# A change to a kernel

A Trainium2 kernel in Tile. Each change is traced through the code before it is run; then its result is given, and at the end why.

## The inputs

From the reference program:

~~~python
D_MODEL = 1024
BATCH = 1
SEQ = 256
DEPTH = 2
GRID_W = 64
CTX_LEN = 256
HEAD_DIM = 64
ROPE_THETA = 10000.0
EPS = 1e-6
N_SUB = 3
N_MOD = 3 * N_SUB
D_FF = 2816
S5_WIDTH = D_MODEL // 2
S5_GROUP = 16
S5_GROUPS = S5_WIDTH // S5_GROUP
S5_STATE = 64
S5_MIN_STEP = 1e-3
S5_MAX_STEP = 1e-1
GA_HEADS = (D_MODEL // 2) // HEAD_DIM
GA_KV = GA_HEADS // 4
AB_IN = S5_WIDTH + (GA_HEADS + 2 * GA_KV) * HEAD_DIM
Q_BLOCK = 128
WIN_HEADS = D_MODEL // HEAD_DIM
WIN_KV = WIN_HEADS // 4
WINDOW = 128
WIN_BLOCK = 128
WIN_IN = (WIN_HEADS + 2 * WIN_KV) * HEAD_DIM
N_EVEN = (DEPTH + 1) // 2
N_ODD = DEPTH // 2
kernel_name = 'hybrid_s5_gqa_swa_macaron_dit'
_drawn_inputs = setup_inputs
def setup_inputs(seed: int = 0) -> dict:
    key = jax.random.key(seed)
    ks = iter(jax.random.split(key, 32))
    f32 = jnp.float32
    def nrm(shape, scale):
        return scale * jax.random.normal(next(ks), shape, f32)
    d = D_MODEL
    g, p, hh = S5_GROUPS, S5_STATE, S5_GROUP
    return {
        'x': nrm((BATCH, SEQ, d), 1.0),
        'c': nrm((BATCH, d), 1.0),
        'ctx': nrm((BATCH, CTX_LEN, d), 1.0),
        'c_ctx': nrm((d,), 1.0),
        'mod_w': nrm((DEPTH, d, N_MOD * d), 0.5 * d ** -0.5),
        'mod_b': nrm((DEPTH, N_MOD * d), 0.01),
        'norm_g': 1.0 + nrm((DEPTH, N_SUB, d), 0.02),
        'ffn_wg': nrm((DEPTH, 2, d, D_FF), d ** -0.5),
        'ffn_wu': nrm((DEPTH, 2, d, D_FF), d ** -0.5),
        'ffn_wd': nrm((DEPTH, 2, D_FF, d), D_FF ** -0.5),
        'w_out': nrm((DEPTH, d, d), d ** -0.5),
        'qk_norm': 1.0 + nrm((DEPTH, 2, HEAD_DIM), 0.02),
        'ab_w_in': nrm((N_EVEN, d, AB_IN), d ** -0.5),
        's5_lam_re': -0.5 + nrm((N_EVEN, 2, g, p), 0.01),
        's5_lam_im': jnp.pi * jnp.arange(p, dtype=f32) + nrm((N_EVEN, 2, g, p), 0.01),
        's5_b_re': nrm((N_EVEN, 2, g, p, hh), (2 * hh) ** -0.5),
        's5_b_im': nrm((N_EVEN, 2, g, p, hh), (2 * hh) ** -0.5),
        's5_c_re': nrm((N_EVEN, 2, g, hh, p), p ** -0.5),
        's5_c_im': nrm((N_EVEN, 2, g, hh, p), p ** -0.5),
        's5_log_step': jax.random.uniform(next(ks), (N_EVEN, 2, g), f32,
                                          math.log(S5_MIN_STEP), math.log(S5_MAX_STEP)),
        's5_d': nrm((N_EVEN, S5_WIDTH), 1.0),
        's5_glu_w': nrm((N_EVEN, 2, S5_WIDTH, S5_WIDTH), S5_WIDTH ** -0.5),
        'win_w_in': nrm((N_ODD, d, WIN_IN), d ** -0.5),
        'win_sink': nrm((N_ODD, WIN_HEADS), 0.5),
    }
def setup_inputs(seed=0):
    import zlib
    import numpy as np
    out = dict(_drawn_inputs(seed))
    spreads = {}
    factors = {'mod_b': 5.682,
     'norm_g': 8.0,
     'qk_norm': 8.0,
     's5_lam_re': 64.0,
     's5_lam_im': 37.736,
     's5_b_re': 51.808,
     's5_b_im': 53.976,
     's5_c_re': 53.112,
     's5_c_im': 55.536,
     's5_log_step': 42.336,
     'win_sink': 8.0}
    for name, (base, spread) in spreads.items():
        noise = np.random.default_rng([zlib.crc32(name.encode()), seed]).standard_normal(out[name].shape)
        drawn = base * np.exp(spread * noise) if base else spread * noise
        out[name] = jnp.asarray(drawn.astype(out[name].dtype))
    for name, factor in factors.items():
        out[name] = (out[name] * factor).astype(out[name].dtype)
    return out
~~~

## The kernel

This version passes the check below. Parts that the changes do not touch are left out, as marked.

~~~python
import math
from contextlib import ExitStack
import numpy as np
import concourse.bass as bass
import concourse.tile as tile
from concourse import mybir
from concourse._compat import with_exitstack
from concourse.masks import make_identity
F32 = mybir.dt.float32
F32R = mybir.dt.float32r
BF16 = mybir.dt.bfloat16
AF = mybir.ActivationFunctionType
OP = mybir.AluOpType
AX = mybir.AxisListType
PSUM = bass.MemoryType.PSUM
DRAM = bass.MemoryType.DRAM
D = 1024
KT = D // 128
NTOK = 512
DFF = 2816
HD = 64
EPS = 1e-6
CTX, LAT = 0, 1
SPAN = [slice(0, 256), slice(256, 512)]
NEG = -1e30
def raw_ap(t, offset, pattern):
    return bass.AP(tensor=t.tensor, offset=t.offset + offset, ap=[list(p) for p in pattern])
@with_exitstack
def hybrid_kernel(ctx: ExitStack, tc: tile.TileContext, x, c, ctx_in, c_ctx, mod_w, mod_b, norm_g, ffn_wg, ffn_wu,
# ... lines 30 to 32 left out
    V, S, G, T = nc.vector, nc.scalar, nc.gpsimd, nc.tensor
    dbg = dbg or {}
    def pool(name, bufs=1, **kw):
        return ctx.enter_context(tc.tile_pool(name=name, bufs=bufs, **kw))
# ... lines 37 to 39 left out
    QL = (1, 2, 2, 2)
    FK = (0, 1, 3, 6)
    MK = (0, 1, 5, 6)
    WK = (0, 1, 4, 6)
    QE = (1, 1, 1, 1)
    LOG = (6,)
    LOG = [(("wkv", 1), ("wq", 0, 0), ("wq", 0, 1), ("wq", 1, 0), ("wq", 1, 1), ("wo1", 0), ("wo1", 1))[i] for i in LOG]
    DM = (5,)
    MB = 1
    AE = (1, 1)
    TN = 1
    TG = 0
    ML = 1
    CN = 1
    PA = (1,)
    WU = 0
    MX = ()
    DP = (0, 0)
    TLS = (3, 3)
    SF = (1, 1)
    SO = 1
    MA = 2
    MW = 2
    AB1 = 6
    WA = 2
    IL = 0
    NW = ((1, 1), (2, 2))
    LD = 3
    KC = 0
    QC = (0, 1, 0, 0)
    WX = 1
    WS = 2
    PG = 1
    WK0 = 7
    XM = ((0, 2), (1, 0))
    RM = {(2, 0): 1, (2, 2): 1, (3, 2): 1, (4, 0): 1}
    FL = (1, 3)
    SPL = (1, 1, 1, 1)
    LT = 0
    GT = 3
    GN = 1
    AH = 26
    KL = ((3, 7), (1, 2), (2, 3), (1, 1))
    TBB = 3
    SB = 1
# ... lines 85 to 92 left out
    dram = pool("dram", space=DRAM)
    def ps(name, tag="mm", shape=(128, 512)):
        return psum.tile(list(shape), F32, name=name, tag=tag, bufs={"mm": 4, "tp": 2, "ms": 2}[tag])
    def tt(name, shape, tag=None, bufs=2, dtype=F32):
        return tmp.tile(list(shape), dtype, name=name, tag=tag or name, bufs=bufs)
    xn, xm = [0], {}
    def xt_(name, shape, dtype=F32, i=None):
        if i is None:
            i = xn[0] = (xn[0] + 1) % 8
        return xw.tile(list(shape), dtype, name=name, tag="x%d" % i)
    ident = const.tile([128, 128], F32, name="ident")
    make_identity(nc, ident)
    ones = const.tile([128, 1], F32, name="ones")
    V.memset(ones, 1.0)
    mhalf = const.tile([128, 1], F32, name="mhalf")
    V.memset(mhalf, -0.5)
    small = {}
    def small_loads():
        rowsA = tt("rowsA", [64, 128], tag="half", bufs=3)
        nc.sync.dma_start(rowsA[0:8], c_ctx.rearrange("(a b) -> a b", b=128))
        nc.scalar.dma_start(rowsA[8:16], c.rearrange("o (a b) -> (o a) b", b=128))
        nc.gpsimd.dma_start(rowsA[16:64], norm_g.rearrange("l s (a b) -> (l s a) b", b=128))
        small["rowsA"] = rowsA
        for l in range(2):
            rowsB = tt("rowsB", [72, 128], tag="hh2", bufs=3)
            nc.scalar.dma_start(rowsB, mod_b[l].rearrange("(a b) -> a b", b=128))
            small["rowsB", l] = rowsB
    colsA = const.tile([128, 64], F32, name="colsA")
    normg = colsA[:, 16:64].rearrange("p (l s k) -> p l s k", l=2, s=3)
    silc = const.tile([128, KT, 32], F32, name="silc")
    V.memset(silc, 0.0)
    one2 = const.tile([128, 2, 32], F32, name="one2")
# ... lines 125 to 127 left out
    modb = const.tile([128, 2, 9, KT], F32, name="modb")
    sel = const.tile([128, 2], F32, name="sel")
# ... lines 130 to 132 left out
    def small_cols():
        pA = ps("pA", "tp")
        T.transpose(pA[:, 0:64], small["rowsA"], ident[0:64, 0:64])
        V.tensor_copy(colsA, pA[:, 0:64])
        S.activation(silc[:, :, 0:2], colsA[:, 0:16].rearrange("p (s k) -> p k s", s=2), AF.Silu)
        for l in range(2):
            pB = ps("pB", "tp")
            T.transpose(pB[:, 0:72], small["rowsB", l], ident[0:72, 0:72])
            V.tensor_copy(modb[:, l], pB[:, 0:72].rearrange("p (j k) -> p j k", j=9))
    m = const.tile([128, 2, 9, KT, 2], F32, name="m")
    xT = resid.tile([128, KT, NTOK], F32, name="xT")
    class Operand:
        def __init__(self, name):
            self.name, self.t = name, [None, None]
            for half in range(2):
                self.renew(half)
        def renew(self, half, dtype=F32R):
            n = "%s%d" % (self.name, half)
            self.t[half] = hpool.tile([128, 2, 4, 256], dtype, name=n, tag=n)
            return self.t[half]
        def __getitem__(self, ix):
            return self.t[ix[2] // 4][ix[:2] + (ix[2] % 4,) + ix[3:]]
    hh, hl = Operand("hh"), Operand("hl")
    def both(p):
        return p.rearrange("p (a b) -> p a b", a=2)
    def tokens(t):
        return t // 2, slice((t % 2) * 128, (t % 2 + 1) * 128)
    bg = []
    lo_q = []
    def tick(hold=False):
        for _ in range(1):
            if not hold:
                flush()
            for _ in range(lo_rate[0]):
                if lo_q:
                    lo_q.pop(0)[1]()
            for g in list(bg):
                if next(g, "end") == "end":
                    bg.remove(g)
    lo_rate = [2]
    calm, calm_n = [], [CN]
    def calm_tick():
        tick()
        for _ in range(calm_n[0]):
            if calm and next(calm[0], "end") == "end":
                calm.pop(0)
    def drain(g):
        n = 0
        for _ in g:
            n += 1
        if g in bg:
            bg.remove(g)
    def split(dst_hi, dst_lo, src, eng=None):
        (S.copy if eng is None else eng.tensor_copy)(dst_hi, src)
        V.tensor_sub(dst_lo, src, dst_hi.bitcast(F32))
    RB = 3
    FIRST = (("abu", 0), ("g", 0, 1, 0), ("g", 1, 0, 0), ("wkv", 0), ("g", 1, 1, 0))
# ... lines 190 to 192 left out
    def fetch():
        while st["fetched"] < len(plan) and st["fetched"] < st["released"] + RB:
            i = st["fetched"]
            kind, key, a, b, srcs = plan[i]
            raw = ring.tile([128, 2048], F32, name="raw", tag="raw", bufs=RB)
            rv = raw[:, 0:a * b].rearrange("p (a b) -> p a b", a=a)
            for dst, src in srcs(rv):
                nc.sync.dma_start(dst, src)
            raws[i] = rv
            st["fetched"] += 1
    def prep(upto):
        while st["prepped"] <= upto and st["prepped"] < st["fetched"]:
# ... lines 205 to 216 left out
            else:
                hi = ring.tile([128, 2048], F32R, name="whi", tag="whi", bufs=2)
                lo = ring.tile([128, 2048], F32R, name="wlo", tag="wlo", bufs=2)
# ... lines 220 to 225 left out
                def lo(eng=G if key in LOG else V, ph=ph, pl_=pl_, src=src, last=j == np_ - 1):
                    lo_part(ph, pl_, src, last, eng)
                if lo_rate[0] == 1:
                    def step(ph=ph, src=src, before=tuple(late)):
                        S.copy(ph, src)
                        for f in before:
                            f()
# ... lines 233 to 242 left out
        def __init__(self, name, a, b, dtype=F32R, i0=None):
            self.n = a // 4
            self.t = [xt_(name, [128, a // 4, b], dtype, 2 * j + (name == "flo") if i0 is None else i0 + j) for j in range(4)]
        def __getitem__(self, ix):
            return self.t[ix[1] // self.n][(ix[0], ix[1] % self.n) + ix[2:]]
    def lo_part(ph, pl_, src, last, eng):
        eng.tensor_sub(pl_, src, ph.bitcast(F32))
        if last:
            st["released"] += 1
            fetch()
    def lo_done(i):
        while lo_q and lo_q[0][0] <= i:
            lo_q.pop(0)[1]()
    def run_mods(n=None):
        while st["cur"] < len(plan) and plan[st["cur"]][0] == "m" and n != 0:
            n = None if n is None else n - 1
            i = st["cur"]
            fetch()
            mod_chunk(plan[i][1], raws.pop(i))
            st["cur"] += 1
            st["released"] += 1
            fetch()
    def ahead():
        i = st["cur"]
        while i < len(plan) and plan[i][0] != "w":
            i += 1
        prep(i)
    def use_raw(key):
        fetch()
        i = next(i for i in raws if plan[i][1] == key)
        return raws.pop(i)
    def done_raw():
        st["released"] += 1
        fetch()
    def use(key, pre=True, mods=True):
        if mods:
            run_mods()
# ... lines 280 to 289 left out
        return prepped.pop(i)
    def w_spec(key, w, r0, nr, c0, ncol):
        plan.append(("w", key, nr, ncol, lambda rv: [
            (rv, w[r0:r0 + nr * 128, c0:c0 + ncol].rearrange("(k p) n -> p k n", p=128))]))
    def m_spec(l, j, ch):
        plan.append(("m", (l, j, ch), 2, 1024, lambda rv: [
            (rv, mod_w[l, ch * 256:(ch + 1) * 256, j * D:(j + 1) * D].rearrange("(k p) n -> p k n", p=128))]))
    def m0_spec(j, cb):
        plan.append(("m", (0, j, -1 - cb), 8, 256, lambda rv: [
            (rv, mod_w[0, :, j * D + cb * 256:j * D + (cb + 1) * 256].rearrange("(k p) n -> p k n", p=128))]))
    def spread(specs, mods):
        ml = [(l, j, ch) for l, j in mods for ch in range(4)]
        n = len(specs)
        done = 0
        for i, sp in enumerate(specs):
            w_spec(*sp)
            want = max(min(i + 1, 4), (len(ml) * (i + 1) + n - 1) // n)
            while done < min(want, len(ml)):
                m_spec(*ml[done])
                done += 1
    FG = ((0, 6), (6, 6), (12, 6), (18, 4))
    def ffn_specs(l, i):
# ... lines 312 to 323 left out
        return o
    def mm3(o, lhs, rhs, start, stop):
        T.matmul(o, lhs[0], rhs[0], start=start, stop=False)
        T.matmul(o, lhs[0], rhs[1], start=False, stop=False)
        T.matmul(o, lhs[1], rhs[0], start=False, stop=stop)
    mod_ps, mod_done = {}, set()
    def mod_finish(l, j, kt, pm, tag="sm"):
        sm = tt("sm", [128, 256], tag=tag, bufs=1 if tag == "sm" else 3)
        V.tensor_copy(sm, pm[:, 0:256])
        pending.append(lambda: mod_finish2(l, j, kt, sm, pm))
    pending = []
    def flush():
        while pending:
            pending.pop(0)()
# ... lines 338 to 387 left out
        def load(i):
            if i < len(items):
                j, c0, k = items[i]
                raw[i] = alloc("mraw", i)
                nc.sync.dma_start(raw[i], mod_w[l, k * 128:(k + 1) * 128, j * D + c0 * width:j * D + (c0 + 1) * width])
# ... lines 393 to 416 left out
    def mod_alloc(hid):
        return lambda name, i: hid.tile([128, 1024], F32, name=name, tag=name, bufs={"mraw": 3, "ma": 2}[name])
    acc, sq_late = {}, {}
    def sq_part(d, s_):
        if s_ in sq_late:
            G.tensor_add(acc[s_], acc[s_], sq_late.pop(s_))
        if d == 0:
            acc[s_] = tt("acc%d" % s_, [128, 256], bufs=1)
            S.activation(acc[s_], xT[:, d, SPAN[s_]], AF.Square)
            return
        sq = tt("sq", [128, 256], tag="half", bufs=3)
        S.activation(sq, xT[:, d, SPAN[s_]], AF.Square)
        sq_late[s_] = sq
# ... lines 430 to 445 left out
        G.tensor_tensor(rr, rs, mhalf.to_broadcast([128, 2]), op=OP.pow)
# ... lines 447 to 450 left out
        sl = SPAN[s_]
# ... lines 452 to 471 left out
        def __init__(self, l, s, streams=(CTX, LAT), wait=NW, lag=1):
            self.k = {s_: -1 for s_ in streams}
            self.g = {s_: self.run(l, s, s_, wait[s_], lag) for s_ in streams}
        def run(self, l, s, s_, wait, lag):
            for k in norm_gen(l, s, s_, wait, lag):
                if k is not None:
                    self.k[s_] = k
                yield
        def start(self, s_):
            bg.append(self.g[s_])
        def need(self, s_, k):
            while self.k[s_] < k:
                next(self.g[s_])
            if k == KT - 1 and self.g[s_] in bg:
                bg.remove(self.g[s_])
        def need_both(self, k):
            for s_ in (CTX, LAT):
                next(self.g[s_])
            for s_ in (CTX, LAT):
                self.need(s_, k)
    def residual(d, psrc, l, j, s_):
        if (l, j, d) not in mod_done:
            flush()
        assert (l, j, d) in mod_done
        sl = SPAN[s_]
        V.scalar_tensor_tensor(xT[:, d, sl], psrc, m[:, l, j, d, s_:s_ + 1], xT[:, d, sl], op0=OP.mult, op1=OP.add)
    def hidden_post(hid, pg, pu, w):
        sg = tt("sg", [128, 512], tag="full", bufs=3)[:, 0:w]
        S.activation(sg, pg, AF.Silu)
        def rest(pu=pu):
            hm = tt("hm", [128, 512], tag="h", bufs=2)[:, 0:w]
            V.tensor_mul(hm, sg, pu)
            a = hid.tile([128, w], F32R, name="ahi", tag="ahi", bufs=7)
            b = hid.tile([128, w], F32R, name="alo", tag="alo", bufs=7)
            split(a, b, hm)
            return a, b
        return rest
    def ffn(l, i, nm, hid, nxt, whole=False):
        mj = 2 if i == 0 else 8
        halves = (None,) if whole else (CTX, LAT)
# ... lines 512 to 597 left out
                    def part(e, f):
                        es = slice(e * 128, (e + 1) * 128)
                        mm3(pds[e], (cd[0][:, f, es], cd[1][:, f, es]), hidden[f], f == 0, f == n - 1)
# ... lines 601 to 623 left out
                def part(s_, d, fs):
                    cd = cds[d // 4]
                    es = slice((d % 4) * 128, (d % 4 + 1) * 128)
                    if (s_, d) not in pds:
                        pds[s_, d] = ps("pd")
                    for f in fs:
                        mm3(pds[s_, d][:, 0:256], (cd[0][:, f, es], cd[1][:, f, es]),
                            (hidden[f][0][:, SPAN[s_]], hidden[f][1][:, SPAN[s_]]), f == 0, f == n - 1)
# ... lines 632 to 644 left out
    def ffn_last(l, i, nm, hid, gB, xo):
        NP = DFF // 256
# ... lines 647 to 700 left out
    gains = const.tile([128, 2, 2, 64], F32, name="gains")
    rp = const.tile([128, 2, 64], F32, name="rp")
    ropeC = const.tile([128, 2, 2, 64], F32, name="ropeC")
    ropeS = const.tile([128, 2, 2, 64], F32, name="ropeS")
    def attn_loads():
        nc.gpsimd.dma_start(gains, raw_ap(qk_norm, 0, [[0, 128], [1, 256]]).rearrange("p (l z d) -> p l z d", l=2, z=2))
        nc.gpsimd.dma_start(sinkb[:, 0], raw_ap(win_sink, 0, [[0, 128], [1, 16]]))
        nc.gpsimd.dma_start(rp, rope.rearrange("(t p) z -> p t z", p=128))
    def rope_tables(l):
        for z in range(2):
            for hf in range(2):
                hs = slice(hf * 32, hf * 32 + 32)
                ho = slice(32 - hf * 32, 64 - hf * 32)
                G.tensor_mul(ropeC[:, z, :, hs], rp[:, :, 0:32], gains[:, l, z, None, hs].to_broadcast([128, 2, 32]))
                G.tensor_mul(ropeS[:, z, :, hs], rp[:, :, 32:64], gains[:, l, z, None, ho].to_broadcast([128, 2, 32]))
            G.tensor_scalar(ropeS[:, z, :, 0:32], ropeS[:, z, :, 0:32], -1.0, None, op0=OP.mult)
    masks = const.tile([128, 3, 128], BF16, name="masks")
    sinkb = const.tile([128, 2, 16], F32, name="sinkb")
    def win_masks():
        mf = tt("mf", [128, 2, 128], tag="half", bufs=3)
        G.memset(mf, 0.0)
        G.affine_select(mf[:, 0], mf[:, 0], pattern=[[-1, 128]], base=0, channel_multiplier=1,
                        compare_op=OP.is_ge, fill=NEG)
        G.affine_select(mf[:, 1], mf[:, 1], pattern=[[1, 128]], base=0, channel_multiplier=-1,
                        compare_op=OP.is_ge, fill=NEG)
        G.tensor_copy(masks[:, 0:2], mf)
        G.tensor_copy(masks[:, 2], ident)
        G.tensor_scalar(sinkb[:, 1], sinkb[:, 0], -1.0, None, op0=OP.mult)
    scr = const.tile([128, 1], F32, name="scr")
    def warm(f):
        S.activation(scr, ones, f)
# ... lines 732 to 751 left out
    def q_gen(ap, psrc, l, t, qT, h0, tok, rq, lag=1, eng=V, wait=1, ce=V):
# ... lines 753 to 759 left out
        for i0 in (0, 4):
            hl = ap.tile([128, 4, 2, 64], F32R, name="qhl", tag="qhl", bufs=2) if l == 0 else xt_("qhl", [128, 4, 2, 64], F32R)
# ... lines 762 to 772 left out
    def k_gen(ap, psrc, nh, l, t, kTh, kTl, tok, lag=(1, 1)):
# ... lines 774 to 776 left out
        G.tensor_tensor(r, ss, mhalf.to_broadcast([128, nh]), op=OP.pow)
# ... lines 778 to 781 left out
        if l:
            kt_ = ap.tile([128, 2, 2, 4, 64], F32R, name="khl", tag="pts%d" % (tok.start // 128))
# ... lines 784 to 800 left out
    def attention(ap, units, qT, rq, kTh, kTl, v, dst, pt_slots, mask=None, sinkb=None):
# ... lines 802 to 804 left out
        def scores(u, kvl):
# ... lines 806 to 813 left out
            for i in range(2):
# ... lines 815 to 817 left out
                if msk is not None:
                    T.matmul(sc[:, msk[1] * 128:(msk[1] + 1) * 128], mask[:, 2], mask[:, msk[0]], start=False, stop=False)
                T.matmul(sc[:, 0:nk], qT[:, h, qcol], kTl[:, kv, 0:nk], start=False, stop=True)
                V.tensor_reduce(mx[:, i:i + 1], sc[:, 0:nk], axis=AX.X, op=OP.max)
                scs.append(sc)
            state[u, kvl] = [scs, mx, None]
        def softmax(u, kvl, prev):
            if (u, kvl) in state:
                qcol, kvp, hg0, nkb, msk = units[u]
                nk = nkb * 128
                scs, mx, _ = state[u, kvl]
                hs = slice((kvp * 2 + kvl) * 4 + hg0, (kvp * 2 + kvl) * 4 + hg0 + 2)
                rqu = rq[:, qcol.start // 128]
                V.tensor_mul(mx[:, 2:4], mx[:, 0:2], rqu[:, 1, hs])
                if sinkb is not None:
                    V.tensor_tensor(mx[:, 2:4], mx[:, 2:4], sinkb[:, 1, hs], op=OP.min)
                    G.tensor_add(mx[:, 4:6], mx[:, 2:4], sinkb[:, 0, hs])
                sm = tt("smx", [128, 8], bufs=3)
                P = []
                for i in range(2):
                    p = xt_("P", [128, 512])
                    S.activation(p[:, 0:nk], scs[i][:, 0:nk], AF.Exp, bias=mx[:, 2 + i:3 + i],
                                 scale=rqu[:, 0, hs.start + i:hs.start + i + 1],
                                 accum_out=sm[:, i:i + 1])
                    P.append(p)
# ... lines 843 to 856 left out
        def transposes(u, kvl):
            P, sm = state[u, kvl]
            nkb = units[u][3]
            pts = pt_slots[pt_n[0] % len(pt_slots)]
            pt_n[0] += 1
            for i in range(2):
                pt = ps("ppt", "tp")
                for kb in range(nkb):
                    T.transpose(pt[:, kb * 128:(kb + 1) * 128], P[i][:, kb * 128:(kb + 1) * 128], ident)
                S.copy(pts[:, 0:nkb, i * 128:(i + 1) * 128], pt[:, 0:nkb * 128].rearrange("p (b q) -> p b q", b=nkb))
            state[u, kvl] = pts
        def values(u):
            qcol, kvp, hg0, nkb, msk = units[u]
            po = ps("po", "ms")
            for kb in range(nkb):
                for kvl in range(2):
                    kv = kvp * 2 + kvl
                    T.matmul(po[kvl * 64:kvl * 64 + 64, 0:256], v[:, kb, kv * 64:kv * 64 + 64], state[u, kvl][:, kb, :],
                             start=kb == 0, stop=kb == nkb - 1, tile_position=(0, kvl * 64))
            for i in range(2):
                hi, lo = dst(u, i)
                V.tensor_copy(hi, po[:, i * 128:(i + 1) * 128])
                V.tensor_sub(lo, po[:, i * 128:(i + 1) * 128], hi.bitcast(F32))
# ... lines 880 to 891 left out
                softmax(*(subs[c_] if c_ < n else (-1, 0)), subs[c_ - 1] if c_ else None)
            if s_ >= TL + 2 and (s_ - TL) % 2 == 0:
                values(subs[s_ - TL - 2][0])
            tick()
        values(subs[n - 1][0])
    at_d = dram.tile([4, 128, 2, 1024], F32, name="at_d")
    me_d = dram.tile([4, 128, 2, 2, 2, 3, 128], F32, name="me_d")
    tab_d = dram.tile([2, 128, 2, 1024], F32, name="tab_d")
    tp_d = dram.tile([240, 512], F32, name="tp_d")
    u_d = dram.tile([512, 512], F32, name="u_d")
    def me_ap(blk, z):
        return me_d[blk // 2][:, blk % 2].rearrange("p e b z n -> p (e b) z n")[:, :, z, :]
    rho8 = const.tile([128, 32], F32, name="rho8")
    def s5_prep(pp):
        xi = {"CT0": 0, "CT1": 1, "ks0": 2, "ks1": 3, "Et0": 4, "Et1": 5}
        na = [0]
        def pt_(name, shape, tag=None, bufs=1):
            tag = tag or name
            if tag == "ats":
                na[0] += 1
                return xt_(name, shape, F32, 6 + na[0] % 2)
            if tag in xi:
                return xt_(name, shape, F32, xi[tag])
            return pp.tile(list(shape), F32, name=name, tag=tag, bufs=bufs)
        E = G
        def cmul(orr, oi, ar, ai, br, bi, t, e=None, t2=None, e2=None):
            e = e or E
            t2, e2 = t if t2 is None else t2, e2 or e
            e.tensor_mul(orr, ar, br)
            e.tensor_mul(t, ai, bi)
            e.tensor_sub(orr, orr, t)
            e2.tensor_mul(oi, ar, bi)
            e2.tensor_mul(t2, ai, br)
            e2.tensor_add(oi, oi, t2)
        dma = nc.sync.dma_start
        late = []
        def out_dma(dst, src):
            late.append((dst, src))
        def flush_dma():
            while late:
                dma(*late.pop(0))
# ... lines 933 to 962 left out
        W = [128, 96]
# ... lines 964 to 971 left out
        G.tensor_tensor(er, ee.to_broadcast(W), xr, op=OP.pow)
# ... lines 973 to 987 left out
        MAGIC = 12582912.0
# ... lines 989 to 1056 left out
        def load_b(r):
            btt = pt_("bt", [128, 2, 16, 16], tag="CB0")
            for z, src in enumerate((b_re, b_im)):
                dma(btt[:, z], raw_ap(src, r * 32768, [[16, 128], [2048, 16], [1, 16]]))
            return btt[:, 0], btt[:, 1]
        def load_c(r):
            crs = []
            for z, src in enumerate((c_re, c_im)):
                cr = pt_("cr%d" % z, [128, 4, 2, 64], tag="Et%d" % z)
                for dup in range(2):
                    dma(cr[:, :, dup, :], raw_ap(src, r * 32768, [[64, 128], [8192, 4], [1, 64]]))
                crs.append(cr)
            return crs
# ... lines 1070 to 1096 left out
        X, Y = pwr[:, :, st], pwi[:, :, st]
# ... lines 1098 to 1102 left out
        KS = []
# ... lines 1104 to 1107 left out
        LAG = 2
        for r in range(2):
# ... lines 1110 to 1114 left out
            CT = [pt_("CT%d" % z, [128, 512]) for z in range(2)]
# ... lines 1116 to 1122 left out
            CB = [pt_("CB%d" % z, [128, 16, 32]) for z in range(2)]
# ... lines 1124 to 1133 left out
            for blk in range(8 + LAG):
                flush_dma()
                if blk < 8:
                    q0 = blk * 2
                    sh4 = [128, 2, 8, 16]
                    A = [pt_("A%d" % z, sh4, bufs=LAG + 1) for z in range(2)]
                    As[blk] = A
                    ta = pt_("ta", sh4)
                    pa = [p[:, ksl, r * 16 + q0:r * 16 + q0 + 2].rearrange("p k q -> p q k")[:, :, :, None].to_broadcast(sh4)
                          for p in (pwr, pwi)]
                    ba = [b_[:, q0:q0 + 2, None, :].to_broadcast(sh4) for b_ in bb]
                    cmul(A[0], A[1], ba[0], ba[1], pa[0], pa[1], ta, G, pt_("te", sh4), V)
                    g0 = blk * 4
                    sh4 = [128, 4, 8, 16]
                    Et = pt_("Et", sh4, tag="Et%d" % (blk % 2))
                    te = pt_("te", sh4)
                    cv = [CT[z][:, g0 * 16:(g0 + 4) * 16].rearrange("p (g h) -> p g h", h=16)[:, :, None, :].to_broadcast(sh4)
                          for z in range(2)]
                    xv = [p[:, kse, r * 32 + g0:r * 32 + g0 + 4].rearrange("p k g -> p g k")[:, :, :, None].to_broadcast(sh4)
                          for p in (X, Y)]
                    V.tensor_mul(Et, cv[0], xv[0])
                    V.tensor_mul(te, cv[1], xv[1])
                    V.tensor_add(Et, Et, te)
                    out_dma(me_ap(blk, 1 + r), Et.rearrange("p g j h -> p g (j h)"))
                if blk >= LAG:
                    q0, Ap = (blk - LAG) * 2, As.pop(blk - LAG)
                    pat = ps("pat", "tp")
                    for i in range(2):
                        for z in range(2):
                            Az = Ap[z][:, i].rearrange("p k h -> p (k h)")
# ... lines 1164 to 1168 left out
                for _ in range(TN):
                    next(tg, None)
                if r == 0 and blk == 7:
                    flush_dma()
                    crs = load_c(1)
# ... lines 1174 to 1184 left out
        if DM:
            calm.append(mod_gen(0, DM, lambda name, i: pt_(name, [128, 512], tag="ats" if name == "mraw" else
                                                           ("CB0", "CB1", "pwr", "pwi")[i], bufs=2 if name == "mraw" else 1), 512))
        sh = pt_("shf", [16, 512], tag="te")
# ... lines 1189 to 1202 left out
        mts = {}
        def mt_load(qd):
            mts[qd] = [pt_("mj%d" % z, [128, 4, 128], tag=("CT%d", "Et%d")[qd % 2] % z) for z in range(2)]
            for z in range(2):
                dma(mts[qd][z], raw_ap(tp_d[:, :], 64 * z * 512 + qd * 128, [[512, 128], [16 * 512, 4], [1, 128]]))
        for qd in range(2):
            mt_load(qd)
        for qd in range(4):
            yield
            yield
            Mg = pt_("Mg", [128, 8, 8, 16], tag="m4")
            for z in range(2):
                G.tensor_copy(Mg[:, :, slice(7 - 4 * z, 3 - 4 * z if z == 0 else None, -1)],
                              mts[qd][z].rearrange("p j (g h) -> p g j h", h=16))
            for hf in range(2):
                G.dma_start(me_ap(qd * 2 + hf, 0), Mg[:, 4 * hf:4 * hf + 4].rearrange("p g j h -> p g (j h)"))
            yield
            if qd < 2:
                mt_load(qd + 2)
        flush_dma()
    def ab_specs():
        w = ab_w_in[0]
# ... lines 1225 to 1230 left out
        for sp in o:
            w_spec(*sp)
        def at_spec(qd):
            plan.append(("s", ("at", qd), 2, 1024, lambda rv: [(rv, at_d[qd])]))
        def me_spec(i):
            plan.append(("s", ("me", i), 12, 128, lambda rv: [
                (rv.rearrange("p (f g) n -> p f (g n)", f=2),
                 me_d[i // 2][:, :, i % 2].rearrange("p f b z n -> p f (b z n)"))]))
        def mx_spec(ch):
            plan.append(("s", ("mx", ch), 8, 256, lambda rv: [
                (rv, mod_w[0, :, 7 * D + ch * 256:7 * D + (ch + 1) * 256].rearrange("(k p) n -> p k n", p=128))]))
        uses = [(S5_TICKS[2 * qd], 3, at_spec, qd) for qd in range(4)]
        uses += [(S5_TICKS[2 * (i // 2) + 1] + S5_LAG[3] + S5_OUT[i // 2] + i % 2, 1, me_spec, i) for i in range(8)]
        uses += [(t, 2, mx_spec, ch) for ch, t in enumerate(MX)]
        for _, _, f, i in sorted(uses, key=lambda u: u[:2]):
            f(i)
        def wo_spec(kh, ch):
            def srcs(rv, cs_=slice(ch * 512, (ch + 1) * 512)):
                if kh == 0:
                    return [(rv, w_out[0, 0:512, cs_].rearrange("(k p) n -> p k n", p=128))]
                return [(rv[64 * kvl:64 * kvl + 64],
                         w_out[0, 512 + 256 * kvl:768 + 256 * kvl, cs_].rearrange("(k p) n -> p k n", p=64))
                        for kvl in range(2)]
            plan.append(("w", ("wo0", kh, ch), 4, 512, srcs))
        wo_spec(1, 0)
        def glu_srcs(z):
            return lambda rv: [(rv[64 * qe:64 * qe + 64, 2 * qp:2 * qp + 2],
                                glu_w[0, z, 256 * qp + 128 * qe:256 * qp + 128 * qe + 128].rearrange("(a f) n -> f a n", a=2))
                               for qp in range(2) for qe in range(2)]
        for z in range(2):
            plan.append(("w", ("glu", z), 4, 512, glu_srcs(z)))
        wo_spec(0, 0)
        wo_spec(1, 1)
        wo_spec(0, 1)
    def mixer_ab(nm, ap, nxt):
        U = ap.tile([128, 32, 64], F32, name="U", tag="U")
# ... lines 1267 to 1269 left out
        for s_ in (CTX, LAT):
            sl = SPAN[s_]
            for cp in range(2):
                if cp == len(cws):
                    cws.append(use(("abu", 1), pre=False))
                for k in range(KT):
                    nm.need(s_, k)
                    for f in range(2):
                        mm3(pus[cp * 2 + f][:, sl], (cws[cp][0][:, k, fsl[f]], cws[cp][1][:, k, fsl[f]]),
                            (hh[:, s_, k], hl[:, s_, k]), k == 0, k == KT - 1)
                    if s_ == CTX and cp == 0 and k in MK:
# ... lines 1281 to 1292 left out
        def u_load(cp):
            for j in range(8):
                nc.sync.dma_start(U[16 * j:16 * j + 16, 16 * cp:16 * cp + 16],
                                  raw_ap(u_d[:, :], cp * 131072 + j * 64, [[512, 16], [8192, 16], [1, 64]]))
        def s5_tab(n):
            qd, r = divmod(n, 2)
            tb = ap.tile([128, 2, 4, 64], F32, name="tbl", tag="tbl", bufs=TBB)
            nc.sync.dma_start(tb, tab_d[r][:, :, qd * 256:(qd + 1) * 256].rearrange("p z (q c) -> p z q c", q=4))
            return tb
        def s5_pe(n, at):
            qd, r = divmod(n, 2)
            psS = ps("psS", "ms", (128, 2, 4, 64))
            for q in range(4):
                for z in range(2):
                    for a in range(2):
                        T.matmul(psS[64 * a:64 * a + 64, z, q, :], at[:, r].rearrange("p (q z a n) -> p q z a n", q=4, z=2, a=2)[:, q, z, a],
                                 U[:, (qd * 4 + q) * 2 + a, :], start=True, stop=True, tile_position=(0, 64 * a))
            sb = ap.tile([128, 2, 4, 64], F32, name="Ssb", tag="Ssb", bufs=SB)
            S.copy(sb, psS)
            return sb
        def s5t(name, bufs=1):
            return ap.tile([128, 4, 64], F32, name=name, tag=name, bufs=bufs)
        s5 = {"tb": {}, "sb": {}, "uu": {}, "H": {}, "py": {}}
        def scan_order(t):
            return t.rearrange("p q (s c) -> p q s c", s=2)
        def chunk_order(t, r):
            t = t.rearrange("p q (s c) -> p q s c", s=2)
            return t[:, :, :, ::-1] if r else t
        def s5_rotate(n, z):
            r = n % 2
            sb, tb = s5["sb"][n], s5["tb"][n]
            co, si = tb[:, 0], tb[:, 1]
            if z == 0:
                s5["uu"][n] = ap.tile([128, 2, 4, 64], F32, name="uu", tag="uu", bufs=2)
            u_ = s5["uu"][n][:, z]
            t2 = tt("t2", [128, 4, 64], tag="sm", bufs=1)
            G.tensor_mul(scan_order(u_), chunk_order(sb[:, z], r), scan_order(co))
            G.tensor_mul(scan_order(t2), chunk_order(sb[:, 1 - z], r), scan_order(si))
            (G.tensor_sub if z else G.tensor_add)(u_, u_, t2)
            if z:
                s5["sb"].pop(n)
                qd = n // 2
                G.tensor_copy(rhoT[:, :, 1:64], rho8[:, r * 16 + qd * 4:r * 16 + qd * 4 + 4, None].to_broadcast([128, 4, 63]))
        def s5_scan(n, z):
            uu = s5["uu"][n]
            tb = s5["tb"][n]
            co, si = tb[:, 0], tb[:, 1]
            if z == 0:
                for i in range(2):
                    u_ = uu[:, i].rearrange("p q c -> p (q c)")
                    V.tensor_tensor_scan(u_, rhoT.rearrange("p q c -> p (q c)"), u_, 0.0, op0=OP.mult, op1=OP.add)
                s5["H"][n] = Hs[n % 4]
            H = s5["H"][n]
            if n % 2 == 0:
                outs = [(slice(1, 64), slice(0, 63))]
            else:
                outs = [(slice(30, None, -1), slice(0, 31)), (slice(63, 31, -1), slice(31, 63))]
            x0, x1, op = (uu[:, 0], uu[:, 1], V.tensor_sub) if z == 0 else (uu[:, 1], uu[:, 0], V.tensor_add)
            pr_, t4 = tt("pr", [128, 4, 64], tag="half", bufs=3), tt("t4", [128, 4, 64], tag="hh2", bufs=3)
            V.tensor_mul(pr_, x0, co)
            V.tensor_mul(t4, x1, si)
            for a in range(2):
                hs = slice(64 * a, 64 * a + 64)
                for o_, i_ in outs:
                    op(H[64 * z:64 * z + 64, :, a, o_], pr_[hs, :, i_], t4[hs, :, i_])
            if z:
                s5["uu"].pop(n)
                s5["tb"].pop(n)
        def s5_half(qd, e):
            if e == 0:
                s5["py"][qd] = ps("py", "ms")
            py = s5["py"][qd]
            wt = use_raw(("me", qd * 2 + e)).rearrange("p (g z) n -> p g z n", z=3)
            for b in range(2):
                sl = slice((2 * e + b) * 128, (2 * e + b + 1) * 128)
                for z in range(3):
                    for hf in range(2):
                        gg_ = hf * 4 + e * 2 + b
                        lhs = s5["H"][2 * qd + z - 1][:, gg_ // 2, gg_ % 2] if z else U[:, qd * 8 + gg_]
                        T.matmul(py[64 * hf:64 * hf + 64, sl], lhs, wt[:, hf * 2 + b, z], start=z == 0, stop=z == 2,
                                 tile_position=(0, 64 * hf))
            done_raw()
        def s5_store(qd):
            qp, qe = divmod(qd, 2)
            if qe == 0:
                tg_ = ("qhl", "tbl")[qp]
                s5["yt", qp] = [ap.tile([128, 4, 2, 64], F32, name="yt", tag=tg_, bufs=(2, TBB)[qp]) for _ in range(2)]
            py = s5["py"].pop(qd).rearrange("p (s j h) -> p s j h", s=4, j=8)
            for jh in range(2):
                S.copy(s5["yt", qp][jh][:, :, qe].rearrange("p j (s h) -> p s j h", h=16), py[:, :, 4 * jh:4 * jh + 4])
        def s5_unit(n):
            if n % 2 == 0:
                s5["at"] = use_raw(("at", n // 2))
            s5["sb"][n] = s5_pe(n, s5["at"])
            if n % 2:
                done_raw()
        def gelu(qp, jh):
            pt = ps("pyt", "tp")
            for j in range(4):
                T.transpose(pt[:, j * 128:(j + 1) * 128], s5["yt", qp][jh][:, j].rearrange("p q f -> p (q f)"), ident)
            g = tt("ge", [128, 2, 256], tag="full", bufs=3)
            S.activation(g.rearrange("p a (j c) -> p a j c", j=4), pt.rearrange("p (j a c) -> p a j c", j=4, a=2),
                         AF.Gelu_apprx_tanh)
            if (qp, jh) == (0, 0):
                hh.renew(0), hl.renew(0)
            hi, lo = (z.t[0][:, jh, 2 * qp:2 * qp + 2] for z in (hh, hl))
            split(hi, lo, g, V if jh else None)
        events = {}
        def at_tick(t, f, *a):
            events.setdefault(t, []).append(lambda: f(*a))
        TU = S5_TICKS
        o_ = S5_LAG
        for q in range(4):
            t1 = TU[2 * q + 1] + S5_OUT[q]
            at_tick(t1 + o_[3], s5_half, q, 0)
            at_tick(t1 + o_[3] + 1, s5_half, q, 1)
            at_tick(t1 + o_[3] + 2, s5_store, q)
        for n in range(8):
            for z in range(2):
                at_tick(TU[n] + o_[1 + z], s5_scan, n, z)
        for n in range(8):
            for z in range(2):
                at_tick(TU[n] + 1 + z * o_[0], s5_rotate, n, z)
        for n in range(8):
            at_tick(TU[n], s5_unit, n)
        for n in range(8):
            at_tick(max(0, TU[n] - 2), lambda n: s5["tb"].update({n: s5_tab(n)}), n)
        def mod_raw(ch):
            mod_chunk((0, 7, -1 - ch), use_raw(("mx", ch)))
            done_raw()
        for ch, t in enumerate(MX):
            at_tick(t, mod_raw, ch)
        at_tick(AH, ahead)
        tg = TU[7] + o_[3] + GT
        for k in range(4):
            at_tick(tg + k // GN, gelu, k // 2, k % 2)
        def s5_gen():
            for t in range(max(events) + 1):
                for f in events.get(t, []):
                    f()
                yield
        Hs = [ap.tile([128, 4, 2, 64], F32, name="H%d" % i) for i in range(4)]
        for i in range(4):
            G.memset(Hs[i][:, :, :, (0, 31)[i % 2]:(1, 32)[i % 2]], 0.0)
        rhoT = ap.tile([128, 4, 64], F32, name="rhoT")
        G.memset(rhoT[:, :, 0:1], 0.0)
        u_load(0)
        kTh = ap.tile([128, 2, 512], F32R, name="kTh")
        kTl = ap.tile([128, 2, 512], F32R, name="kTl")
        v = ap.tile([128, 4, 128], F32, name="v")
        qT = ap.tile([128, 8, 512], F32R, name="qT", tag="big")
# ... lines 1444 to 1457 left out
        rq = ap.tile([128, 4, 2, 8], F32, name="rq")
# ... lines 1459 to 1474 left out
        attention(ap, units, qT, rq, kTh, kTl, v,
                  lambda u, i: tuple(z[:, u // 4, 4 + units[u][2] + i, tokens(u // 2)[1]] for z in (hh, hl)),
                  [z[:, s_] for z in (hh.renew(0, F32), hl.renew(0, F32)) for s_ in (CTX, LAT)])
        gc = ap.tile([128, 2, 2, 4, 256], F32R, name="gc", tag="big")
        def cat(z, s_, k):
            return (hh, hl)[z][:, s_, k] if k >= 4 else gc[:, z, s_, k]
        def wo(pd, cw, c0, k, s_, first, last):
            mm3(both(pd) if s_ is None else pd, [w[:, k % 4, c0:c0 + 128] for w in cw],
                [cat(z, slice(None) if s_ is None else s_, k) for z in range(2)], first, last)
        wA = use(("wo0", 1, 0))
        pds = [ps("pwo") for _ in range(4)]
        for d in range(4):
            for k in range(4, 8):
                wo(pds[d], wA, d * 128, k, None, k == 4, False)
            tick()
        drain(sg_)
# ... lines 1491 to 1528 left out
        def finish(d, pd, s_):
            residual(d, pd, 0, 5, s_)
            sq_part(d, s_)
            tick()
# ... lines 1533 to 1548 left out
    def win_specs():
# ... lines 1550 to 1552 left out
        for hf in range(2):
            for i in range(2):
                w_spec(("wq", hf, i), w, 512 * i, 4, hf * 512, 512)
        for dp in range(4):
            def srcs(rv, cs_=slice(dp * 256, (dp + 1) * 256)):
                r = []
                for kvp in range(2):
                    for kvl in range(2):
                        r0 = kvp * 512 + kvl * 256
                        r.append((rv[64 * kvl:64 * kvl + 64, kvp * 4:kvp * 4 + 4, :],
                                  w_out[1, r0:r0 + 256, cs_].rearrange("(k p) n -> p k n", p=64)))
                return r
            plan.append(("w", ("wo1", dp), KT, 256, srcs))
    def mixer_win(nm, ap, nxt):
        kTh = ap.tile([128, 4, 512], F32R, name="kTh1")
        kTl = ap.tile([128, 4, 512], F32R, name="kTl1")
        v = ap.tile([128, 4, 256], F32, name="v1")
        qT = ap.tile([128, 16, 256], F32R, name="qT1")
        rq = ap.tile([128, 2, 2, 16], F32, name="rq1")
# ... lines 1572 to 1593 left out
        for hf in range(2):
# ... lines 1595 to 1613 left out
        attention(ap, units, qT, rq, kTh, kTl, v,
                  lambda u, i: tuple(z[:, LAT, units[u][1] * 4 + units[u][2] + i, units[u][0]] for z in (hh, hl)),
                  [ap.tile([128, 4, 256], F32, name="pts%d" % i) for i in range(4)], mask=masks, sinkb=sinkb)
# ... lines 1617 to 1628 left out
        def xo_part(half):
            for t in range(2):
                for k in range(4):
                    T.transpose(pxs[half * 2 + t][:, k * 128:(k + 1) * 128],
                                xT[:, half * 4 + k, 256 + t * 128:256 + (t + 1) * 128], ident)
# ... lines 1634 to 1642 left out
    def dump(name):
        if name in dbg:
            nc.sync.dma_start(dbg[name], xT)
# ... lines 1646 to 1661 left out
    NP = DFF // 256
# ... lines 1663 to 1670 left out
    for t in range(4):
        xnat.append(ring.tile([128, 2048], F32, name="xnat", tag="whi" if t < 2 else "wlo", bufs=2))
# ... lines 1673 to 1694 left out
    with tc.tile_pool(name="hid", bufs=1) as hid, tc.tile_pool(name="prep", bufs=1) as pp:
# ... lines 1696 to 1709 left out
        def nxt():
            drain(pg_)
            for g in calm:
                drain(g)
            calm.clear()
            calm_n[0] = 1
            return Norm(0, 1)
        nm = ffn(0, 0, nm, hid, nxt, whole=True)
    with tc.tile_pool(name="mix0", bufs=1) as ap:
        nm = mixer_ab(nm, ap, Norm(0, 2))
    dump("x1")
    with tc.tile_pool(name="hid2", bufs=1) as hid:
        def nxt(s_, tables=None):
            assert not calm
            if tables is not None:
                rope_tables(tables)
            return Norm(1, s_)
# ... lines 1727 to 1730 left out
    with tc.tile_pool(name="mix1", bufs=1) as ap:
        nm, pxs = mixer_win(nm, ap, lambda: Norm(1, 2, (LAT,), wait={LAT: (0, 1)}))
    dump("x4")
    with tc.tile_pool(name="hid3", bufs=1) as hid:
        gB = hid.tile([128, 1024], F32, name="gB")
        xo = hid.tile([128, 2, 1024], F32, name="xo")
# ... lines 1737 to 1751 left out
_INS = ['x', 'c', 'ctx', 'c_ctx', 'mod_w', 'mod_b', 'norm_g', 'ffn_wg', 'ffn_wu', 'ffn_wd', 'w_out', 'qk_norm', 'ab_w_in',
        's5_lam_re', 's5_lam_im', 's5_b_re', 's5_b_im', 's5_c_re', 's5_c_im', 's5_log_step', 's5_d', 's5_glu_w',
        'win_w_in', 'win_sink']
_OUTS = [((1, 256, 1024), 'float32')]
def _rope_table():
    t = np.arange(256)
    inv = np.float32(10000.0) ** (-np.arange(16, dtype=np.float32) / np.float32(16))
    ang = np.concatenate([(t // 64).astype(np.float32)[:, None] * inv, (t % 64).astype(np.float32)[:, None] * inv], axis=1)
    return np.concatenate([np.cos(ang), np.sin(ang)], axis=1).astype(np.float32)
def kernel(**inputs):
# ... lines 1762 to 1766 left out
    for name, a in given:
        a = np.ascontiguousarray(a)
        arrays[f"in_{name}_dram"] = a
        args.append(nc.dram_tensor(f"in_{name}_dram", a.shape, mybir.dt.from_np(a.dtype), kind="ExternalInput").ap())
    for i, (shape, dtype) in enumerate(_OUTS):
        args.append(nc.dram_tensor(f"out_{i}_dram", shape, mybir.dt.from_np(np.dtype(dtype)), kind="ExternalOutput").ap())
# ... lines 1773 to 1777 left out
~~~

## The check

Each version is built for the chip and then run in the instruction-level simulator with its race detector on. The run must end, and the outputs must be finite and agree with the reference within bounds. A version can fail by a data race, a semaphore race, a deadlock, NaN or inf, wrong values, a read of memory that it has not written, or a refusal by the build. The simulator fills memory that was never written with NaN and refuses most reads of bytes that still belong to an earlier tile. Tile gives a tile its slot at its first write; tiles of one tag take their slots in the order in which the code first writes them, while other ready work may be reordered; a deadlock over slots is found when the kernel is built.

## Change 1, to the kernel above

~~~diff
--- before.py
+++ after.py
@@ -895,12 +895,15 @@
             tick()
         values(subs[n - 1][0])
     at_d = dram.tile([4, 128, 2, 1024], F32, name="at_d")
-    me_d = dram.tile([4, 128, 2, 2, 2, 3, 128], F32, name="me_d")
+    mu_d = dram.tile([4, 128, 2, 2, 2, 128], F32, name="mu_d")
+    mh_d = dram.tile([4, 2, 2, 64, 2, 2, 2, 128], F32, name="mh_d")
     tab_d = dram.tile([2, 128, 2, 1024], F32, name="tab_d")
     tp_d = dram.tile([240, 512], F32, name="tp_d")
     u_d = dram.tile([512, 512], F32, name="u_d")
-    def me_ap(blk, z):
-        return me_d[blk // 2][:, blk % 2].rearrange("p e b z n -> p (e b) z n")[:, :, z, :]
+    def mu_ap(blk):
+        return mu_d[blk // 2][:, blk % 2].rearrange("p e b n -> p (e b) n")
+    def mh_ap(blk, r, z):
+        return mh_d[blk // 2][:, :, :, blk % 2, r, z].rearrange("e b p n -> p (e b) n")
     rho8 = const.tile([128, 32], F32, name="rho8")
     def s5_prep(pp):
         xi = {"CT0": 0, "CT1": 1, "ks0": 2, "ks1": 3, "Et0": 4, "Et1": 5}
@@ -1154,7 +1157,8 @@
                     V.tensor_mul(Et, cv[0], xv[0])
                     V.tensor_mul(te, cv[1], xv[1])
                     V.tensor_add(Et, Et, te)
-                    out_dma(me_ap(blk, 1 + r), Et.rearrange("p g j h -> p g (j h)"))
+                    for z in range(2):
+                        out_dma(mh_ap(blk, r, z), Et[64 * z:64 * z + 64].rearrange("p g j h -> p g (j h)"))
                 if blk >= LAG:
                     q0, Ap = (blk - LAG) * 2, As.pop(blk - LAG)
                     pat = ps("pat", "tp")
@@ -1215,7 +1219,7 @@
                 G.tensor_copy(Mg[:, :, slice(7 - 4 * z, 3 - 4 * z if z == 0 else None, -1)],
                               mts[qd][z].rearrange("p j (g h) -> p g j h", h=16))
             for hf in range(2):
-                G.dma_start(me_ap(qd * 2 + hf, 0), Mg[:, 4 * hf:4 * hf + 4].rearrange("p g j h -> p g (j h)"))
+                G.dma_start(mu_ap(qd * 2 + hf), Mg[:, 4 * hf:4 * hf + 4].rearrange("p g j h -> p g (j h)"))
             yield
             if qd < 2:
                 mt_load(qd + 2)
@@ -1234,8 +1238,10 @@
             plan.append(("s", ("at", qd), 2, 1024, lambda rv: [(rv, at_d[qd])]))
         def me_spec(i):
             plan.append(("s", ("me", i), 12, 128, lambda rv: [
-                (rv.rearrange("p (f g) n -> p f (g n)", f=2),
-                 me_d[i // 2][:, :, i % 2].rearrange("p f b z n -> p f (b z n)"))]))
+                (rv[:, 0:8].rearrange("p g n -> p (g n)"),
+                 mh_d[i // 2][i % 2].rearrange("b p f r z n -> (b p) (f r z n)")),
+                (rv[:, 8:12].rearrange("p (f b) n -> p f (b n)", f=2),
+                 mu_d[i // 2][:, :, i % 2].rearrange("p f b n -> p f (b n)"))]))
         def mx_spec(ch):
             plan.append(("s", ("mx", ch), 8, 256, lambda rv: [
                 (rv, mod_w[0, :, 7 * D + ch * 256:7 * D + (ch + 1) * 256].rearrange("(k p) n -> p k n", p=128))]))
@@ -1254,9 +1260,10 @@
             plan.append(("w", ("wo0", kh, ch), 4, 512, srcs))
         wo_spec(1, 0)
         def glu_srcs(z):
-            return lambda rv: [(rv[64 * qe:64 * qe + 64, 2 * qp:2 * qp + 2],
-                                glu_w[0, z, 256 * qp + 128 * qe:256 * qp + 128 * qe + 128].rearrange("(a f) n -> f a n", a=2))
-                               for qp in range(2) for qe in range(2)]
+            return lambda rv: [(rv[p0:p0 + 16, 2 * qp:2 * qp + 2],
+                                glu_w[0, z, r0:r0 + 32].rearrange("(a h) n -> h a n", a=2))
+                               for qp in range(2) for qe in range(2) for s in range(4)
+                               for p0, r0 in [(64 * qe + 16 * s, 256 * qp + 128 * qe + 32 * s)]]
         for z in range(2):
             plan.append(("w", ("glu", z), 4, 512, glu_srcs(z)))
         wo_spec(0, 0)
@@ -1351,10 +1358,8 @@
             pr_, t4 = tt("pr", [128, 4, 64], tag="half", bufs=3), tt("t4", [128, 4, 64], tag="hh2", bufs=3)
             V.tensor_mul(pr_, x0, co)
             V.tensor_mul(t4, x1, si)
-            for a in range(2):
-                hs = slice(64 * a, 64 * a + 64)
-                for o_, i_ in outs:
-                    op(H[64 * z:64 * z + 64, :, a, o_], pr_[hs, :, i_], t4[hs, :, i_])
+            for o_, i_ in outs:
+                op(H[:, z, :, o_], pr_[:, :, i_], t4[:, :, i_])
             if z:
                 s5["uu"].pop(n)
                 s5["tb"].pop(n)
@@ -1362,15 +1367,19 @@
             if e == 0:
                 s5["py"][qd] = ps("py", "ms")
             py = s5["py"][qd]
-            wt = use_raw(("me", qd * 2 + e)).rearrange("p (g z) n -> p g z n", z=3)
-            for b in range(2):
-                sl = slice((2 * e + b) * 128, (2 * e + b + 1) * 128)
-                for z in range(3):
-                    for hf in range(2):
-                        gg_ = hf * 4 + e * 2 + b
-                        lhs = s5["H"][2 * qd + z - 1][:, gg_ // 2, gg_ % 2] if z else U[:, qd * 8 + gg_]
-                        T.matmul(py[64 * hf:64 * hf + 64, sl], lhs, wt[:, hf * 2 + b, z], start=z == 0, stop=z == 2,
-                                 tile_position=(0, 64 * hf))
+            wt = use_raw(("me", qd * 2 + e))
+            wh = wt[:, 0:8].rearrange("p (f r z) n -> p f r z n", f=2, r=2)
+            for hf in range(2):
+                out = [py[64 * b:64 * b + 64, (2 * hf + e) * 128:(2 * hf + e + 1) * 128] for b in range(2)]
+                for b in range(2):
+                    T.matmul(out[b], U[:, qd * 8 + hf * 4 + e * 2 + b], wt[:, 8 + hf * 2 + b], start=True, stop=False,
+                             tile_position=(0, 64 * b))
+                for r in range(2):
+                    for z in range(2):
+                        for b in range(2):
+                            bs = slice(64 * b, 64 * b + 64)
+                            T.matmul(out[b], s5["H"][2 * qd + r][bs, z, hf * 2 + e], wh[bs, hf, r, z], start=False,
+                                     stop=r == z == 1, tile_position=(64 * b, 64 * b))
             done_raw()
         def s5_store(qd):
             qp, qe = divmod(qd, 2)
@@ -1431,7 +1440,7 @@
                 for f in events.get(t, []):
                     f()
                 yield
-        Hs = [ap.tile([128, 4, 2, 64], F32, name="H%d" % i) for i in range(4)]
+        Hs = [ap.tile([128, 2, 4, 64], F32, name="H%d" % i) for i in range(4)]
         for i in range(4):
             G.memset(Hs[i][:, :, :, (0, 31)[i % 2]:(1, 32)[i % 2]], 0.0)
         rhoT = ap.tile([128, 4, 64], F32, name="rhoT")
~~~

### Trace

1. The diff, in order.
 - `me_d` becomes `mu_d` [4,128,2,2,2,128] and `mh_d` [4,2,2,64,2,2,2,128], both DRAM; `me_ap` becomes `mu_ap` and `mh_ap`.
 - In `s5_prep` the `Et` store becomes two late DMAs, one per 64-partition half.
 - The `Mg` store goes to `mu_ap`.
 - `me_spec` fills one `raw` tile with two DMAs: columns 0:8 from `mh_d`, 8:12 from `mu_d`.
 - `glu_srcs` loads 16 pieces of 16 partitions in place of 4 of 64.
 - `s5_scan` writes `H[:, z, :, o_]` over all 128 partitions.
 - `s5_half` swaps the roles of `hf` and `b` in `py` (tag "ms") and uses row tiles at 0 and 64.
 - `Hs` is shaped [128,2,4,64] instead of [128,4,2,64].

2. DRAM writes. `mu_ap(blk)` picks `mu_d[blk//2][:, blk%2]`, dims p e b n, viewed [128,4,128]. The source `Mg[:, 4*hf:4*hf+4]` is also [128,4,128]. Trips qd=0,hf=0; qd=1,hf=1; qd=3,hf=1 give blk 0, 3, 7, so all of `mu_d` is written.
 `mh_ap(blk, r, z)` leaves e b p n after the three integer indices, with f = blk%2. In elements, p has stride 1024, b 65536 and e 131072, so (e b) merges and the view is [64,4,128]. `Et[64*z:64*z+64]` flattened is [64,4,128]. With 8 blocks, 2 directions and 2 halves, all of `mh_d` is written.

3. Is partition half z of `Et` really the real/imaginary component? Previously `H[64 * z:64 * z + 64, ...]` was contracted with the full 128 rows of `Et`, so row 64z+p of the weight belonged to component z, state p. The new stores keep that meaning.

4. Could the delayed stores outlive `Et`? `Et` alternates x4 and x5 by `blk % 2`. The entry queued at blk 0 is issued by `flush_dma()` at the start of blk 1, before blk 2 writes the same tag. Blk 7 is flushed at `r == 0 and blk == 7` before `load_c(1)`, which reuses the Et tags, or at the top of trip 8. The inner `for z` binds a name whose printed later uses are loops of their own. `while late` empties both entries. No stale source remains.

5. Reads by `me_spec`. For i=0: qd 0, e 0. `mh_d[0][0]` has b p f r z n; (b p) merges since 64·1024 is b's stride, giving [128,1024] for `rv[:, 0:8]`, also 8·128. Partition 64b+p therefore holds state p of group parity b.
 `mu_d[0][:, :, 0]` gives p f (b n) = [128,2,256] against `rv[:, 8:12]` as [128,2,256]. For i=7 the indices are 3 and 1, in range. The 12·128 = 1536 columns fit the 2048-column tile. The plan order and keys are unchanged; both DRAM tensors are Tile tiles, so these reads depend on the stores as reads of `me_d` did. Every column of the slice is covered.

6. Scan. The S5 matmul writes `psS[64 * a:64 * a + 64, z, q, :]`, so `uu`, `pr_` and `t4` have partition 64a+p, free (q, c). The new result is at partition 64a+p, index (z, q, c): destination and inputs are [128,4,63] for even n, and [128,4,31] then [128,4,32] for odd n. All three operands start at partition 0 of SBUF, so the different-quadrant hazard of VectorE described in the Trainium skill (VectorE page) does not arise; the old form had it for a≠z only on output.
 Zero columns: the memset covers index 0 for even H and 31 for odd H over all z and q. Odd slices write 30..0 and 63..32, leaving 31 zero. Every column of H is written before a matmul reads it.

7. Does the contraction pick the right group? Group gg = hf·4 + e·2 + b. The old lookup was q = gg//2 = 2hf+e, a = gg%2 = b. The new lhs is `H[2*qd + r][bs, z, hf*2+e]`: the same q, and b through its partitions. For e=1, hf=1, b=1: q=3, a=1, gg=7, and U index qd·8+7. The weight `wh[bs, hf, r, z]` is f=hf, parity b, state p. Summing z over 64 rows each replaces one 128-row product. H index 2qd+r equals the old 2qd+z−1.

8. PSUM accumulation. `py` is one 2 KiB bank. For hf=0, e=0 the two U matmuls start columns 0:128 at partitions 0:64 and 64:128. Four matmuls then follow on each, `stop=r == z == 1` being true only at r=1,z=1. Does a later `start` clear an open group? The b=1 start touches quadrants 2 and 3 only, and the hf=1 starts at columns 256:384 come after both hf=0 groups ended. Data are not cleared by it. Over e=0,1 and hf=0,1 column blocks 0,2,1,3 are filled, so `s5_store` reads a full bank.

9. Do row tiles collide in that bank? The new matmuls are at (0,0) and (64,64), each 64 rows by 64 columns, and may overlap in time. The Trainium skill (PSUM page) quotes the vendor that different row tiles may not access one bank together, while it measures the error for one bank × quadrant and finds different quadrants clean for pairs of engines. Here row tile 0 writes only quadrants 0–1 and row tile 64 only 2–3. The same output half is never written by two disjoint row tiles: the 128-row U matmul shares rows with both. The byte ranges are disjoint, but the vendor's stricter wording leaves some risk that a conservative bank check objects.
 Legality otherwise: lhs and rhs start at partition 64b, output at 64b, so `tile_position=(64 * b, 64 * b)` matches, as the TensorE page requires. All operands are F32 in SBUF; output N is 128.

10. Feature order after `py`. Half b, slot s=2hf+e means gg = 2s + b; it was 4·half + s. `s5_store` places slot s at f = 16s+h; the transpose puts partition 64qe+16s+h, column half a. `gelu` writes k = 2qp + a. Channel = 256qp + 128qe + 32s + 16a + h.
 `glu_srcs` loads `rv[64qe+16s : +16, 2qp+a]` from row r0 + 16a + h with r0 = 256qp+128qe+32s: equal. First trip: p0=0, r0=0; middle (qp 0, qe 1, s 2): 96, 192; last (1,1,3): 112, 480, ending at row 512. Shapes are [16,2,512] on both sides, and the 16 pieces cover 128 partitions and 4 k's.

11. Does another reader depend on the old channel order? `wo_spec(0, ...)` uses plain row order 0:512, which never matched the gelu layout, so it consumes the GLU output; that output's order is set by weight columns, which are unchanged. The GLU body is partly left out, so an elementwise use of gelu's layout there cannot be excluded by sight, but the old layout would also have disagreed with plain `w_out` order.

12. Space: H tiles stay at 512 floats per partition, DRAM totals are equal, the raw ring is unchanged. WAR on `Hs[n % 4]` keeps its tick schedule and Tile's tracking.

13. Weighing. Layouts on both sides of every moved tensor agree, and no read precedes its writer. The riskiest new access is the pair of row-tiled matmuls into one bank; `out = [py[64 * b:64 * b + 64, ...` keeps them in different quadrants. The forecast is a pass, with a bank conflict as the remaining doubt.

Verdict before the run: it passes the check (chance of passing: 83 in 100).

### Result

The version passed the check. It also gave the right result on a Trainium2 chip.

## Why change 1 passed

A near version failed with a data race:

~~~text
PsumBankConflict: PSUM bank conflict (core 0): PE WRITE(py_5130) and the earlier PE WRITE(py_5130) both use PSUM bank 6, partitions 0-31, and nothing orders them: the earlier instruction is PE instruction #2660 and engine PE is only synchronized with PE instructions through #2619. PSUM collision: two Tensor Engine matmuls from different row tiles (stationary operands at SBUF partitions 0 and 64, tiling mode 64x64) write the same PSUM bank quadrant (partitions 0-63 and 0-63) without ordering. The PE array runs different row tiles of one tiling mode concurrently; on trn2 this is NRT error 1004 (PSUM_COLLISION) at 4 or more fp32 columns per matmul and silently wrong sums at 1-2 columns.
[cut]
~~~

From that version to this one (the hunks that bear on the fault; one other is left out):

~~~diff
--- before.py
+++ after.py
@@ -1369,15 +1370,15 @@
             wt = use_raw(("me", qd * 2 + e))
             wh = wt[:, 0:8].rearrange("p (f r z) n -> p f r z n", f=2, r=2)
-            out = lambda b, hf: py[64 * hf:64 * hf + 64, (2 * e + b) * 128:(2 * e + b + 1) * 128]
-            for b in range(2):
-                bs = slice(64 * b, 64 * b + 64)
-                for hf in range(2):
-                    T.matmul(out(b, hf), U[:, qd * 8 + hf * 4 + e * 2 + b], wt[:, 8 + hf * 2 + b], start=True, stop=False,
-                             tile_position=(0, 64 * hf))
+            for hf in range(2):
+                out = [py[64 * b:64 * b + 64, (2 * hf + e) * 128:(2 * hf + e + 1) * 128] for b in range(2)]
+                for b in range(2):
+                    T.matmul(out[b], U[:, qd * 8 + hf * 4 + e * 2 + b], wt[:, 8 + hf * 2 + b], start=True, stop=False,
+                             tile_position=(0, 64 * b))
                 for r in range(2):
                     for z in range(2):
-                        for hf in range(2):
-                            T.matmul(out(b, hf), s5["H"][2 * qd + r][bs, z, hf * 2 + e], wh[bs, hf, r, z], start=False,
-                                     stop=r == z == 1, tile_position=(64 * b, 64 * hf))
+                        for b in range(2):
+                            bs = slice(64 * b, 64 * b + 64)
+                            T.matmul(out[b], s5["H"][2 * qd + r][bs, z, hf * 2 + e], wh[bs, hf, r, z], start=False,
+                                     stop=r == z == 1, tile_position=(64 * b, 64 * b))
             done_raw()
         def s5_store(qd):
~~~

The likeliest break was `s5_half`. Its contraction is now split into 64-row matmuls, stationary operands at partitions 0 and 64, both accumulating into the single bank of `py`. The TensorE page says matmuls on distinct row groups run concurrently. The PSUM page says TensorE writes from different row tiles of one tiling mode into one bank × quadrant raise `PSUM_COLLISION`. The message states the same rule for modes of 64x64.

In the passing version `out = [py[64 * b:64 * b + 64, ...` and `tile_position=(64 * b, 64 * b)` tie output half to row tile: row tile 0 writes quadrants 0–1, row tile 64 quadrants 2–3, for every `hf`, `r`, `z`, `e`. Writes to one half by these matmuls come from one row tile only. The `U` matmuls use all 128 rows.

The near version had `out = lambda b, hf: py[64 * hf:64 * hf + 64, ...]` with `tile_position=(64 * b, 64 * hf)`, so row tiles 0 and 64 both wrote each half. Its message names `py_5130`, bank 6, stationary operands at 0 and 64, and partitions "0-63 and 0-63", with PE ordered only through #2619. Different columns did not help. By that `tile_position`, the printed partitions make the pair a `b` 0 and a `b` 1 matmul, both with `hf` 0; their `e`, `r` and `z` are not printed.

The trace in hindsight. The forecast was right. Step 9 decided it: it saw that each row tile keeps to its own half of `py`.

Step 6 is false in "the old form had it for a≠z only on output": the hang condition needs two SBUF inputs starting in different quadrants, and the old inputs `pr_[hs, :, i_]` and `t4[hs, :, i_]` both started at 64a, so the old form never had it.

Step 9's doubt about the vendor's whole-bank wording is settled for the checker by the simulator pass, and the correct chip result shows no harm for this pattern. Step 11 rested on the left-out GLU body; the correct result settles that doubt too.

To carry over. When a contraction is split into row-tiled matmuls that share a PSUM bank, check that each bank × quadrant is written by only one row tile of that tiling mode, or that the writes of different row tiles are ordered; disjoint columns do not separate them.
